# A change to a kernel

A Trainium2 kernel in raw Bass. Each change is traced through the code before it is run; then its result is given, and at the end why.

## The inputs

From the reference program:

~~~python
D_MODEL = 1024
BATCH = 1
SEQ = 512
DEPTH = 2
N_META = 16
S5_WIDTH = 512
S5_GROUP = 16
S5_GROUPS = S5_WIDTH // S5_GROUP
S5_STATE = 64
DT_MIN = 1e-3
DT_MAX = 1e-1
LRU_WIDTH = 512
LRU_HEADS = 8
LRU_HEAD_DIM = LRU_WIDTH // LRU_HEADS
CONV_WIDTH = 4
LRU_C = 8.0
N_BRANCH = 2
D_IN = S5_WIDTH + 2 * LRU_WIDTH + N_BRANCH * D_MODEL
DENSE_FF = 3 * D_MODEL
N_EXPERTS = 8
TOP_K = 2
EXPERT_FF = 3 * D_MODEL // 2
MOE_BLOCK = 256
N_DENSE = (DEPTH + 1) // 2
N_MOE = DEPTH // 2
EPS = 1e-6
kernel_name = "hybrid_s5_rglru_gated_moe_trunk"
~~~

The reference program's inputs, by name, type and shape:

~~~text
x: float32 [1, 512, 1024]
meta_tokens: float32 [16, 1024]
mix_norm: float32 [2, 1024]
w_in: float32 [2, 1024, 3584]
merge_bias: float32 [2, 2048]
s5_lambda_re: float32 [2, 32, 64]
s5_lambda_im: float32 [2, 32, 64]
s5_log_dt: float32 [2, 32]
s5_b_re: float32 [2, 32, 64, 16]
s5_b_im: float32 [2, 32, 64, 16]
s5_c_re: float32 [2, 32, 16, 64]
s5_c_im: float32 [2, 32, 16, 64]
s5_d: float32 [2, 512]
s5_w_glu: float32 [2, 512, 512]
s5_b_glu: float32 [2, 512]
s5_w_proj: float32 [2, 512, 1024]
lru_conv_w: float32 [2, 4, 512]
lru_conv_b: float32 [2, 512]
lru_w_rgate: float32 [2, 8, 64, 64]
lru_b_rgate: float32 [2, 512]
lru_w_igate: float32 [2, 8, 64, 64]
lru_b_igate: float32 [2, 512]
lru_lambda: float32 [2, 512]
lru_w_proj: float32 [2, 512, 1024]
w_out: float32 [2, 1024, 1024]
ffn_norm: float32 [2, 1024]
dense_w_gate: float32 [1, 1024, 3072]
dense_w_up: float32 [1, 1024, 3072]
dense_w_down: float32 [1, 3072, 1024]
router_w: float32 [1, 1024, 8]
router_b: float32 [1, 8]
moe_w_gate: float32 [1, 8, 1024, 1536]
moe_w_up: float32 [1, 8, 1024, 1536]
moe_w_down: float32 [1, 8, 1536, 1024]
final_norm: float32 [1024]
~~~

## The kernel

This version passes the check below. Parts that the changes do not touch are left out, as marked.

~~~python
from contextlib import ExitStack
import concourse.bass as bass
from concourse import mybir
F32 = mybir.dt.float32
F32R = mybir.dt.float32r
ALU = mybir.AluOpType
ACT = mybir.ActivationFunctionType
AX_X = mybir.AxisListType.X
P = 128
D = 1024
DK = D // P
META = 16
T = 512 + META
TH = T // 2
LAYERS = 2
W5 = 512
MT = W5 // P
GROUPS, GC, GS = 32, 16, 64
L = P // GC
NC = T // L
GB = 4
NB = GROUPS // GB
PADW = (2 * L - 1) * GC
SP2 = LAYERS * GROUPS
FF = 1536
FT = FF // P
# ... lines 27 to 32 stand in the diff
RING = 3
U_IN = 28
U_GLU = 2
U_MIX = U_IN + U_GLU + 8 + 8
U_FF = 3 * FT
STEP = 6
UNITS = LAYERS * U_MIX + (2 + EXPERTS) * U_FF
# ... lines 40 to 50 stand in the diff
        def region(nbytes):
            start = cursor[0]
            cursor[0] += (nbytes + 31) // 32 * 32
            return start
        def place(name, shape, dt=F32, at=None):
            n = 4
            for s in shape[1:]:
                n *= s
            if at is None:
                start = region(n)
            else:
                start = at[0]
                at[0] += (n + 31) // 32 * 32
                assert at[0] <= at[1], name
            return nc.alloc_sbuf_tensor_at(name, shape, dt, offset=start)
# ... lines 66 to 68 left out
        def sem(name):
            return ctx.enter_context(nc.semaphore(name))
        H = shared(4 * 2 * DK * T)
        h = H()
# ... lines 73 to 78 stand in the diff
        wh = [place(f"wh{i}", [P, UNIT], F32R) for i in range(RING)]
        wl = [place(f"wl{i}", [P, UNIT], F32R) for i in range(RING)]
        FFR = shared(4 * 2 * FT * T)
        f = FFR()
# ... lines 83 to 110 left out
        by = place("by", [P, GB, GC], at=f)
# ... lines 112 to 116 left out
        LR = shared(4 * (14 * T + T + 3 + 8))
# ... lines 118 to 122 left out
        th = place("th", [P, 2, T], at=f)
        xpad = place("xpad", [P, T + 3], at=f)
        uperm = place("uperm", [P, MT, L, NC], at=[LR()[0] + 4 * 8 * T, LR()[1]])
# ... lines 126 to 137 stand in the diff
        ys = place("ys", [P, 2, GB, NC])
        rs = place("rs", [P, T], at=[LR()[0] + 4 * 8 * T, LR()[1]])
        cols = place("cols", [P, NCOL])
# ... lines 141 to 151 left out
        ones = place("ones", [P, P])
        ident = place("ident", [P, P])
# ... lines 154 to 156 left out
        lg = place("lg", [P, TB, EXPERTS])
        cmp1 = place("cmp1", [P, TB, EXPERTS, EXPERTS], at=[UU()[0], UU()[1]])
        cmp2 = place("cmp2", [P, TB, EXPERTS, EXPERTS], at=[UU()[0] + 4 * TB * 64, UU()[1]])
        rank = place("rank", [P, TB, EXPERTS])
# ... lines 161 to 167 stand in the diff
        raw_landed = [sem(f"raw_landed{i}") for i in range(RING)]
        hi_ready = [sem(f"hi_ready{i}") for i in range(RING)]
        lo_ready = [sem(f"lo_ready{i}") for i in range(RING)]
        unit_done = [sem(f"unit_done{i}") for i in range(RING)]
        acc_free = [sem(f"acc_free{i}") for i in range(2)]
        x_landed, small_landed = sem("x_landed"), sem("small_landed")
        const_ready = sem("const_ready")
        hs_ready, sq_ready, ss_ready, rms_ready = sem("hs_ready"), sem("sq_ready"), sem("ss_ready"), sem("rms_ready")
        hn_ready, xh_ready, xl_ready = sem("hn_ready"), sem("xh_ready"), sem("xl_ready")
# ... lines 177 to 183 left out
        gates_ready = sem("gates_ready")
        pb_landed = [sem("pb_landed0"), sem("pb_landed1")]
        wg_landed = sem("wg_landed")
        m1t_ready, tab_ready, c_ready = sem("m1t_ready"), sem("tab_ready"), sem("c_ready")
        p1_done, p2_done, p3_done = sem("p1_done"), sem("p2_done"), sem("p3_done")
        m_act, m_dve, m2_ready, rot_ready = sem("m_act"), sem("m_dve"), sem("m2_ready"), sem("rot_ready")
        ys_ready, y_out, y_in = sem("ys_ready"), [sem("y_out0"), sem("y_out1")], sem("y_in")
        y1_ready, y1h_ready, y1l_ready = sem("y1_ready"), sem("y1h_ready"), sem("y1l_ready")
# ... lines 192 to 202 stand in the diff
        def use(u, more=0):
            return u % RING, u // RING + more
        def halves(x):
# ... lines 206 to 212 left out
        ff_u = [U_MIX, 2 * U_MIX + 2 * U_FF]
        ff_acc = [ACC_MIX, 2 * ACC_MIX + 2 * ACC_FF]
        ff_e0 = [0, 2]
        ff_n = [2, EXPERTS]
        hs_at_norm = [0, 8, 24, 32, 96]
        def slot_of(k):
            return divmod(k - 4, 3) if k >= 4 else (None, None)
        KIND = [("u", m) for m in range(MT)]
# ... lines 221 to 224 left out
        def _(sp):
            sp.dma_start(cols[:, :], cols_d).then_inc(small_landed, 16)
            for m in range(DK):
                sp.dma_start(hs[:, m, :], xT[:, m, :]).then_inc(x_landed, 16)
            for u in range(RING):
                sp.dma_start(raw[u][:, :], W[u, :, :]).then_inc(raw_landed[u], 16)
            with sp.Fori(1, UNITS // RING) as it:
                for s in range(RING):
                    sp.wait_ge(lo_ready[s], it)
                    sp.dma_start(raw[s][:, :], W[it * RING + s, :, :]).then_inc(raw_landed[s], 16)
            for u in range(UNITS // RING * RING, UNITS):
# ... lines 236 to 245 stand in the diff
            chain = [0]
            def link(ins):
                chain[0] += 1
                ins.then_inc(pool_chain, 1)
                pool.wait_ge(pool_chain, chain[0])
            def tt(out, a, b, op):
                link(g.tensor_tensor(out, a, b, op))
# ... lines 253 to 307 left out
            for k in range(1, 7):
                ar, ai = sqr[:, k - 1, :], sqi[:, k - 1, :]
                tt(t1, ar, ar, ALU.mult)
                tt(t2, ai, ai, ALU.mult)
                tt(t3, ar, ai, ALU.mult)
                tt(sqr[:, k, :], t1, t2, ALU.subtract)
# ... lines 314 to 319 stand in the diff
                for b in range(2):
                    pool.dma_start(pbuf[:, b, :, :], s5m[l, b, :, :, :]).then_inc(pb_landed[b], 16)
                link(g.memset(m1t[:, :, L * GC:PADW], 0.0))
# ... lines 323 to 325 left out
                for b in range(NB):
# ... lines 327 to 366 left out
                    for i in range(1, 7):
# ... lines 368 to 378 left out
                        last = g.tensor_tensor(sinT[:, :, k:k + n], z2, z4, ALU.add)
                        if i < 6:
                            link(last)
# ... lines 382 to 390 stand in the diff
            chain = [0]
            def link(ins):
                chain[0] += 1
                ins.then_inc(act_chain, 1)
                act.wait_ge(act_chain, chain[0])
            def split_hi(u, more=0):
                if isinstance(u, int) and isinstance(more, int) and u + RING * more >= UNITS:
                    return
                s, n = use(u, more)
                act.wait_ge(raw_landed[s], n * 16 + 16)
                if u >= RING:
                    act.wait_ge(unit_done[s], n)
                a.activation(wh[s][:, :], raw[s][:, :], ACT.Copy).then_inc(hi_ready[s], 1)
            def arrived(u, more=0):
                s, n = use(u, more)
                act.wait_ge(unit_done[s], n + 1)
            def norm(i):
                for m in range(DK):
                    if i == 0:
                        act.wait_ge(x_landed, 16 * DK)
                    else:
                        act.wait_ge(hs_ready, hs_at_norm[i] - DK + m + 1)
                    a.activation(hn[:, m, :], hs[:, m, :], ACT.Square).then_inc(sq_ready, 1)
# ... lines 414 to 420 stand in the diff
                    a.activation(xh[:, m, :], hn[:, m, :], ACT.Copy).then_inc(xh_ready, 1)
            def lru_pair(l, q):
                n = l * 2 + q
# ... lines 424 to 560 left out
            def down(u0, e, last):
                more = e * (U_FF // RING)
                for j in range(FT):
                    if not (last and j >= FT - 2):
                        split_hi(u0 + 2 * FT + j + 2, more)
# ... lines 566 to 580 left out
            for l in range(LAYERS):
                if l:
                    for m in range(DK):
                        act.wait_ge(hs_ready, hs_at_norm[2] - DK + m + 1)
                    act.dma_start(hs_d, hs[:, :, :]).then_inc(hs_saved, 16)
# ... lines 586 to 607 stand in the diff
            chain = [0]
            def link(ins):
                chain[0] += 1
                ins.then_inc(dve_chain, 1)
                dve.wait_ge(dve_chain, chain[0])
            def tt(out, a, b, op):
                return v.tensor_tensor(out, a, b, op)
            def split_lo(u, more=0):
                if isinstance(u, int) and isinstance(more, int) and u + RING * more >= UNITS:
                    return
                s, n = use(u, more)
                dve.wait_ge(hi_ready[s], n + 1)
                tt(wl[s][:, :], raw[s][:, :], wh[s][:, :].bitcast(F32), ALU.subtract).then_inc(lo_ready[s], 1)
            def arrived(u, more=0):
# ... lines 622 to 644 stand in the diff
                w = lambda k: col("conv_w", l, 4 * k + m)
                if n == 0:
                    dve.wait_ge(c_ready, 1)
                dve.wait_ge(acc_free[0], mix_acc[l] + 2 + m + 1)
                link(v.tensor_scalar(xc[:, m, :], xpad[:, 0:T], w(0), col("conv_b", l, m), ALU.mult, ALU.add))
                for k in range(1, 4):
                    last = v.scalar_tensor_tensor(out=xc[:, m, :], in0=xpad[:, k:k + T], scalar=w(k),
# ... lines 652 to 775 left out
            def expert(l, u0, e, e_all):
                with dve.Fori(0, 2 * FT // STEP) as it:
                    more = e * (U_FF // RING) + it * (STEP // RING)
                    for i in range(STEP // 2):
# ... lines 780 to 782 left out
                        split_lo(u + 3, more)
                        arrived(u + 1, more)
                        uses = e * ACC_FF + it * (STEP // 2) + (i + ff_acc[l] + 1)
# ... lines 786 to 795 stand in the diff
            def down(l, u0, e, e_all, last):
                more = e * (U_FF // RING)
                for j in range(FT):
# ... lines 799 to 859 left out
            for l in range(LAYERS):
                if l:
                    norm(2)
                    mixer(1)
                    norm(3)
                    k = slice(0, TOK)
# ... lines 866 to 872 stand in the diff
                    tt(cmp1[k], other, mine, ALU.is_gt)
                    link(tt(cmp2[k], other, mine, ALU.is_equal))
# ... lines 875 to 880 stand in the diff
                    link(v.reduce_max(v2[k], gtmp[k], AX_X))
                    tt(v2[k], v2[k], v1[k], ALU.subtract).then_inc(d_ready, 1)
                    dve.wait_ge(ex_ready, 1)
# ... lines 884 to 902 stand in the diff
            def free(s, n):
                if not isinstance(n, int) or n > 0:
                    pe.wait_ge(acc_free[s], n)
            def unit(u, jobs, more=0):
                s, n = use(u, more)
                pe.wait_ge(lo_ready[s], n + 1)
                for k, a, hi, lo, first, last in jobs:
                    w_hi, w_lo = (x[s][:, k * P:(k + 1) * P] for x in (wh, wl))
# ... lines 911 to 916 left out
            def norm(i):
                if i == 0:
                    pe.wait_ge(const_ready, 1)
                for m in range(DK):
                    pe.wait_ge(sq_ready, i * DK + m + 1)
                    for b in range(2):
                        ins = mm(side[:, b, 0:TH], ones[:, :], hn[:, m, b * TH:(b + 1) * TH],
                                 start=m == 0, stop=m == DK - 1)
                ins.then_inc(ss_ready, 1)
# ... lines 926 to 1016 left out
            def down(l, u0, e, e_all):
                more = e * (U_FF // RING)
                for q in range(FT // 3):
                    tiles = [(2 * q + i, k) for i in range(2) for k in range(FT)]
                    for j in range(3):
                        jobs = []
                        for p, (m, k) in enumerate(tiles[8 * j:8 * j + 8]):
                            jobs.append((p, m % 2, fh[:, k, :], fl[:, k, :], k == 0, k == FT - 1))
                        pe.wait_ge(fl_ready, e_all * FT + (8 if q == 0 and j == 0 else FT))
                        for m, k in tiles[8 * j:8 * j + 8]:
                            if k == 0:
                                free(m % 2, e * ACC_FF + (ff_acc[l] + FT + q))
                        unit(u0 + 2 * FT + 3 * q + j, jobs, more)
# ... lines 1030 to 1032 left out
            for l in range(LAYERS):
                if l:
                    norm(2)
# ... lines 1036 to 1054 stand in the diff
                    down(l, ff_u[l], e, e + ff_e0[l])
# ... lines 1056 to 1065 stand in the diff
    return DK * (1, 4)[l]
def xl_mix_end(l):
    return xh_at_mix(l) + DK
def layout(inputs):
    import numpy as np
    a = {k: np.asarray(v) for k, v in inputs.items()}
    arrays = {}
    x = np.concatenate([a["meta_tokens"], a["x"][0]], axis=0)
    tiles = lambda v: np.moveaxis(v.reshape(-1, P, *v.shape[1:]), 0, 1)
    arrays["xT"] = tiles(x.T)
    W = np.empty((UNITS, P, UNIT), np.float32)
    at = [0]
# ... lines 1078 to 1086 left out
        put(np.stack([g, u], axis=1).reshape(-1, P, P))
# ... lines 1088 to 1104 left out
                ffn(a["moe_w_gate"][0, e], a["moe_w_up"][0, e], a["moe_w_down"][0, e])
    assert at[0] == UNITS
    arrays["W"] = W
# ... lines 1108 to 1115 stand in the diff
    cols[:, c:c + LAYERS * n] = np.tile(a["s5_d"].reshape(SP2, GC).T, (L, 1))
    arrays["cols"] = cols
    lam = [np.tile(a[k].reshape(SP2, GS).T, (2, 1)) for k in ("s5_lambda_re", "s5_lambda_im")]
# ... lines 1119 to 1123 left out
    m = np.stack(both, axis=2).reshape(LAYERS, P, 4, NB, GB * GC)
    arrays["s5m"] = m.transpose(0, 3, 1, 2, 4)
    wr, wi = (a[k].reshape(LAYERS, MT, P, LRU_WB).transpose(0, 2, 1, 3) for k in ("lru_w_rgate", "lru_w_igate"))
# ... lines 1127 to 1132 stand in the diff
    from concourse import bacc
    from concourse.bass_utils import run_bass_kernel_spmd
# ... lines 1135 to 1144 stand in the diff
~~~

## The check

Each version is built for the chip and then run in the instruction-level simulator with its race detector on. The run must end, and the outputs must be finite and agree with the reference within bounds. A version can fail by a data race, a semaphore race, a deadlock, NaN or inf, wrong values, a read of memory that it has not written, or a refusal by the build. The simulator fills memory that was never written with NaN and refuses most reads of bytes that still belong to an earlier tile.

## Change 1, to the kernel above

~~~diff
--- before.py
+++ after.py
@@ -27,6 +27,13 @@
 EXPERTS = 8
 TOK = 88
 TB = T // TOK
+S = 216
+SH = S // 2
+QMAX = -(-T // S) - 1
+EXTRA = 2 * T // S
+SLOTS = (EXPERTS + EXTRA) * S
+ZROWS = 8
+U32 = mybir.dt.uint32
 EPS = 1e-6
 LRU_C = 8.0
 UNIT = 8 * P
@@ -40,11 +47,11 @@
 ACC_MIX, ACC_FF = 28, 16
 COLS, _at = {}, 0
 for _name, _n in (("mix_norm", 8), ("ffn_norm", 8), ("merge_bias", 16), ("conv_w", 16), ("conv_b", 4),
-                  ("b_r", 4), ("b_i", 4), ("lam", 4), ("b_glu", 4), ("s5_d", 32), ("final_norm", 4)):
+                  ("b_r", 4), ("b_i", 4), ("lam", 4), ("b_glu", 4), ("s5_d", 32)):
     COLS[_name] = (_at, _n)
     _at += LAYERS * _n
 NCOL = _at
-def build(nc, xT, W, cols_d, s5p, s5m, wg, rw, rb, out, hs_d, u_d, y_d, g_d):
+def build(nc, xT, W, cols_d, s5p, s5m, wg, rw, rb, fg, out, hs_d, u_d, y_d, xg_d, yg_d):
     ctx = ExitStack()
     with ctx:
         cursor = [16512]
@@ -73,6 +80,7 @@
         hs = place("hs", [P, DK, T], at=h)
         hn = place("hn", [P, DK, T], at=h)
         gates = place("gates", [P, 2 * DK, T], at=H())
+        xh_at = cursor[0]
         xh = place("xh", [P, DK, T], F32R)
         xl = place("xl", [P, DK, T], F32R)
         raw = [place(f"raw{i}", [P, UNIT]) for i in range(RING)]
@@ -126,12 +134,12 @@
         f = LR()
         gt = place("gt", [P, 2, T], at=f)
         ft = place("ft", [P, 2, T], at=f)
-        gbc = place("gbc", [P, EXPERTS, T], at=f)
+        f = [LR()[0] + 4 * 12 * T, LR()[1]]
+        zero = place("zero", [P, D], at=f)
         f = LR()
         pp = {n: place("p_" + n, [P, SP2], at=f) for n in
               ("lr", "li", "ldt", "dt", "ang", "k", "red", "red2", "sin", "cos", "mag", "num", "den",
                "rden", "t1", "t2", "t3")}
-        tri = place("tri", [P, EXPERTS, EXPERTS], at=f)
         UU = shared(4 * GROUPS * NC)
         uu = place("uu", [P, GROUPS, NC], at=UU())
         yt = place("yt", [P, MT, L, NC], at=UU())
@@ -161,7 +169,52 @@
         gate = place("gate", [P, TB, EXPERTS])
         gtmp = place("gtmp", [P, TB, EXPERTS])
         v1, v2, ex, g1, g2 = (place(n, [P, TB]) for n in ("v1", "v2", "ex", "g1", "g2"))
-        gT = place("gT", [EXPERTS, T], at=LR())
+        idx = place("idx", [P, 2, TB], U32)
+        tab = place("tab", [P, EXTRA + 1], U32)
+        ssq = place("ssq", [P, TB])
+        f = [xh_at, xh_at + 4 * 2 * DK * T]
+        hn_tok = place("hn_tok", [TOK, TB, D], at=f)
+        f = [xh_at, xh_at + 4 * 2 * DK * T]
+        xgh = place("xgh", [P, DK, S], F32R, at=f)
+        xgl = place("xgl", [P, DK, S], F32R, at=f)
+        f = FFR()
+        fgh = place("fgh", [P, FT, S], F32R, at=f)
+        fgl = place("fgl", [P, FT, S], F32R, at=f)
+        hs_tok = place("hs_tok", [TOK, TB, D], at=f)
+        gmb = place("gmb", [TOK, D], at=f)
+        f = LR()
+        tri = place("tri", [P, EXPERTS, EXPERTS], at=f)
+        tris = place("tris", [P, TOK], at=f)
+        sel1 = place("sel1", [P, TB, EXPERTS], at=f)
+        sel2 = place("sel2", [P, TB, EXPERTS], at=f)
+        mask = place("mask", [P, TB, EXPERTS], at=f)
+        off = place("off", [P, TB + 1, EXPERTS], at=f)
+        pos = place("pos", [P, TB, EXPERTS], at=f)
+        qq = place("qq", [P, TB, EXPERTS], at=f)
+        big = place("big", [P, TB, EXPERTS], at=f)
+        slot = place("slot", [P, TB, EXPERTS], at=f)
+        ev, oneE, extra, incl, ebase, xtmp = (place(n, [P, EXPERTS], at=f) for n in
+                                              ("ev", "oneE", "extra", "incl", "ebase", "xtmp"))
+        iv = place("iv", [P, EXTRA], at=f)
+        oneI = place("oneI", [P, EXTRA], at=f)
+        in1 = place("in1", [P, EXTRA, EXPERTS], at=f)
+        in2 = place("in2", [P, EXTRA, EXPERTS], at=f)
+        tabf = place("tabf", [P, EXTRA + 1], at=f)
+        sf = place("sf", [P, 2, TB], at=f)
+        f = [LR()[0] + 4 * 3 * T, LR()[1]]
+        gx = place("gx", [P, S], at=f)
+        fx = place("fx", [P, S], at=f)
+        xt = place("xt", [SH, 2, D], at=f)
+        f = H()
+        f[0] += 4 * DK * T
+        y_t = place("y_t", [P, DK, S], at=f)
+        ytok = place("ytok", [SH, 2, D], at=f)
+        f = H()
+        ya = place("ya", [TOK, 2, D], at=f)
+        yb = place("yb", [TOK, 2, D], at=f)
+        f = [xh_at, xh_at + 4 * 2 * DK * T]
+        ot = place("ot", [TOK, 2, D], at=f)
+        sqt = place("sqt", [TOK, D], at=f)
         assert cursor[0] <= nc.sbuf_usable_end
         acc = ctx.enter_context(nc.psum_tensor("acc", [P, 2, 2, 512], F32))
         side = ctx.enter_context(nc.psum_tensor("side", [P, 4, 512], F32))
@@ -192,11 +245,19 @@
         sg_ready, y2_ready, y2h_ready, y2l_ready = sem("sg_ready"), sem("y2_ready"), sem("y2h_ready"), sem("y2l_ready")
         mg_ready = sem("mg_ready")
         g_ready, f_ready, fh_ready, fl_ready = sem("g_ready"), sem("f_ready"), sem("fh_ready"), sem("fl_ready")
-        lg_done, gate_ready, gT_done, gT_ready, g_out, g_in, ex_ready, d_ready = (
-            sem(n) for n in ("lg_done", "gate_ready", "gT_done", "gT_ready", "g_out", "g_in", "ex_ready", "d_ready"))
+        lg_done, ex_ready, d_ready, mask_ready, pos_done, slot_ready, tab_ready2 = (
+            sem(n) for n in ("lg_done", "ex_ready", "d_ready", "mask_ready", "pos_done", "slot_ready", "table_ready"))
+        zero_set, zeroed, tok_done, hn_tok_ready, hs_tok_ready, scattered, gm_landed = (
+            sem(n) for n in ("zero_set", "zeroed", "tok_done", "hn_tok_ready", "hs_tok_ready", "scattered", "gm_landed"))
+        xt_landed, xt_read, xgh_ready, xgl_ready = (sem(n) for n in ("xt_landed", "xt_read", "xgh_ready", "xgl_ready"))
+        fx_ready, fgh_ready, fgl_ready = sem("fx_ready"), sem("fgh_ready"), sem("fgl_ready")
+        y_tr, ytok_ready, y_stored, tail_free = sem("y_tr"), sem("ytok_ready"), sem("y_stored"), sem("tail_free")
+        ya_in, sum_ready, rms2_ready, sq2_ready, ot_ready = (
+            [sem("ya_in0"), sem("ya_in1")], sem("sum_ready"), sem("rms2_ready"), sem("sq2_ready"), sem("ot_ready"))
         out_done = sem("out_done")
         act_chain, dve_chain, pool_chain = sem("act_chain"), sem("dve_chain"), sem("pool_chain")
         block = ctx.enter_context(nc.Block())
+        ZDMAS = -(-SLOTS // P) - (-EXTRA * S // P)
         def col(name, layer, tile):
             at, n = COLS[name]
             return cols[:, at + layer * n + tile:at + layer * n + tile + 1]
@@ -236,10 +297,21 @@
                 s, n = use(u)
                 sp.wait_ge(lo_ready[s], n)
                 sp.dma_start(raw[s][:, :], W[u, :, :]).then_inc(raw_landed[s], 16)
-            for m in range(DK):
-                sp.wait_ge(hn_ready, 4 * DK + m + 1)
-                sp.dma_start(out[:, m, :], hn[:, m, :]).then_inc(out_done, 16)
-            sp.wait_ge(out_done, 16 * DK)
+            sp.wait_ge(tab_ready2, 1)
+            n_extra = sp.value_load(tab[0:1, 0:1], min_val=0, max_val=EXTRA)
+            with sp.If(n_extra > 0):
+                with sp.Fori(0, n_extra) as i:
+                    e = sp.value_load(tab[0:1, bass.ds(i + 1, 1)], min_val=0, max_val=EXPERTS - 1)
+                    with sp.Fori(0, U_FF // RING) as it:
+                        for j in range(RING):
+                            s, n = use(UNITS + j, i * (U_FF // RING) + it)
+                            sp.wait_ge(lo_ready[s], n)
+                            sp.dma_start(raw[s][:, :], W[e * U_FF + it * RING + (ff_u[1] + j), :, :])\
+                              .then_inc(raw_landed[s], 16)
+            for t in range(TB):
+                sp.wait_ge(ot_ready, t + 1)
+                sp.dma_start(out[t * TOK:(t + 1) * TOK, :], ot[:, t % 2, :]).then_inc(out_done, 16)
+            sp.wait_ge(out_done, 16 * TB)
         @block.gpsimd
         def _(pool):
             g = nc.gpsimd
@@ -314,6 +386,15 @@
                 tt(sqi[:, k, :], t3, t3, ALU.add)
             for l in range(LAYERS):
                 if l:
+                    pool.wait_ge(hs_ready, hs_at_norm[1])
+                    link(g.memset(zero[:, :], 0.0))
+                    for z in range(0, SLOTS, P):
+                        n = min(P, SLOTS - z)
+                        pool.dma_start(xg_d[z:z + n, :], zero[0:n, :]).then_inc(zeroed, 16)
+                    for z in range(EXPERTS * S, SLOTS, P):
+                        n = min(P, SLOTS - z)
+                        pool.dma_start(yg_d[z:z + n, :], zero[0:n, :]).then_inc(zeroed, 16)
+                    pool.wait_ge(zeroed, ZDMAS * 16)
                     pool.wait_ge(hs_ready, hs_at_norm[2])
                 for r in range(2):
                     pool.dma_start(gw[:, r, :, :], wg[l, :, r, :, :]).then_inc(wg_landed, 16)
@@ -382,9 +463,41 @@
                     last.then_inc(tab_ready, 1)
                     pool.wait_ge(tab_ready, done + 1)
             pool.wait_ge(xl_ready, 5 * DK)
+            pool.dma_start(gmb[:, :], fg).then_inc(gm_landed, 16)
+            link(g.memset(tris[:, :], 1.0))
+            link(g.affine_select(out=tris[:, :], in_=tris[:, :], compare_op=ALU.is_gt, fill=0.0, base=0,
+                                 pattern=[[1, TOK]], channel_multiplier=-1))
             link(g.memset(tri[:, :, :], 1.0))
             g.affine_select(out=tri[:, :, :], in_=tri[:, :, :], compare_op=ALU.is_gt, fill=0.0, base=0,
                             pattern=[[1, EXPERTS], [-1, EXPERTS]], channel_multiplier=0).then_inc(const_ready, 1)
+            pool.wait_ge(zeroed, ZDMAS * 16)
+            pool.wait_ge(slot_ready, 1)
+            for t in range(TB):
+                pool.wait_ge(hn_tok_ready, t + 1)
+                for k in range(2):
+                    pool.indirect_dma_start(xg_d, bass.IndirectOffsetOnAxis(ap=idx[0:TOK, k, t:t + 1], axis=0),
+                                            hn_tok[:, t, :], None).then_inc(scattered, 16)
+            pool.wait_ge(scattered, 2 * TB * 16)
+            def rows(d, b):
+                return d[bass.ds(b * S, S), :].rearrange("(h p) c -> p h c", h=2)
+            pool.dma_start(xt[:, :, :], xg_d[0:S, :].rearrange("(h p) c -> p h c", h=2)).then_inc(xt_landed, 16)
+            with pool.Fori(1, EXPERTS) as b:
+                pool.wait_ge(xt_read, b)
+                pool.dma_start(xt[:, :, :], rows(xg_d, b)).then_inc(xt_landed, 16)
+            pool.wait_ge(tab_ready2, 1)
+            n_extra = pool.value_load(tab[0:1, 0:1], min_val=0, max_val=EXTRA)
+            with pool.If(n_extra > 0):
+                with pool.Fori(0, n_extra) as i:
+                    pool.wait_ge(xt_read, i + EXPERTS)
+                    pool.dma_start(xt[:, :, :], rows(xg_d, i + EXPERTS)).then_inc(xt_landed, 16)
+            pool.wait_ge(y_stored, (n_extra + (EXPERTS + 1)) * 16)
+            for t in range(TB):
+                if t >= 2:
+                    pool.wait_ge(sum_ready, t - 1)
+                for k, dst in ((0, ya), (1, yb)):
+                    pool.indirect_dma_start(dst[:, t % 2, :], None, yg_d,
+                                            bass.IndirectOffsetOnAxis(ap=idx[0:TOK, k, t:t + 1], axis=0))\
+                        .then_inc(ya_in[t % 2], 16)
         @block.scalar
         def _(act):
             a = nc.scalar
@@ -414,7 +527,7 @@
                 act.wait_ge(ss_ready, i + 1)
                 link(a.activation(halves(rs[:, :]), side[:, 0:2, 0:TH], ACT.Copy, scale=1.0 / D))
                 a.activation(rs[:, :], rs[:, :], ACT.Sqrt, bias=EPS).then_inc(rms_ready, 1)
-                if i == 4:
+                if i == 3:
                     return
                 for m in range(DK):
                     act.wait_ge(hn_ready, i * DK + m + 1)
@@ -586,22 +699,76 @@
                     norm(2)
                     mixer(1)
                     norm(3)
-                    act.wait_ge(d_ready, 1)
-                    a.activation(ex[0:TOK, :], v2[0:TOK, :], ACT.Exp).then_inc(ex_ready, 1)
-                    act.wait_ge(gT_done, 1)
-                    for i in range(2):
-                        link(a.activation(gT[:, i * TH:(i + 1) * TH], side[0:EXPERTS, 1 + i, 0:TH], ACT.Copy))
-                    act.dma_start(g_d, gT[:, :]).then_inc(g_out, 16)
-                    act.wait_ge(g_out, 16)
-                    act.wait_ge(mg_ready, 2 * DK)
-                    act.dma_start(gbc[:, :, :], g_d.partition_broadcast(P)).then_inc(g_in, 16)
+                    continue
                 with act.Fori(0, ff_n[l] - 1) as e:
                     expert(l, ff_u[l], e, e + ff_e0[l])
                     down(ff_u[l], e, False)
                 e = ff_n[l] - 1
                 expert(l, ff_u[l], e, e + ff_e0[l])
-                down(ff_u[l], e, l == LAYERS - 1)
-            norm(4)
+                down(ff_u[l], e, False)
+            act.wait_ge(mg_ready, 2 * DK)
+            act.wait_ge(d_ready, 1)
+            a.activation(ex[0:TOK, :], v2[0:TOK, :], ACT.Exp).then_inc(ex_ready, 1)
+            for t in range(TB):
+                act.wait_ge(tok_done, t + 1)
+                a.activation(hn_tok[:, t, :].rearrange("p (b c) -> p b c", b=2), side[0:TOK, 0:2, :],
+                             ACT.Copy).then_inc(hn_tok_ready, 1)
+            a.nop().then_inc(y_stored, 16)
+            def gather_hi(b):
+                act.wait_ge(xt_read, b + 1)
+                for c in range(4):
+                    a.activation(xgh[:, 2 * c:2 * c + 2, :], side[:, c, 0:2 * S].rearrange("p (m s) -> p m s", m=2),
+                                 ACT.Copy).then_inc(xgh_ready, 1)
+            def moe_block(b, nxt, ahead):
+                more, u0 = b * (U_FF // RING), ff_u[1]
+                def hi(i, extra=0):
+                    if ahead or i < U_FF:
+                        split_hi(u0 + i, more + extra)
+                with act.Fori(0, 2 * FT // STEP) as it:
+                    inner = it * (STEP // RING)
+                    for i in range(STEP // 2):
+                        m = it * (STEP // 2) + i
+                        split_hi(u0 + 2 * i + 2, more + inner)
+                        arrived(u0 + 2 * i, more + inner)
+                        a.activation(gx[:, :], acc[:, 0, 0, 0:S], ACT.Silu).then_inc(acc_free[0], 1)
+                        split_hi(u0 + 2 * i + 3, more + inner)
+                        act.wait_ge(fx_ready, b * FT + m + 1)
+                        a.activation(fgh[:, m, :], fx[:, :], ACT.Copy).then_inc(fgh_ready, 1)
+                for j in range(FT):
+                    hi(2 * FT + j + 2)
+                    if j == 1 and nxt:
+                        gather_hi(b + 1)
+                    if j in (7, FT - 1):
+                        rows_back(b, 0 if j == 7 else 1)
+            def rows_back(b, c):
+                act.wait_ge(y_tr, 2 * b + c + 1)
+                if c == 0:
+                    act.wait_ge(y_stored, b * 16 + 16)
+                a.activation(ytok[:, :, c * 512:(c + 1) * 512], side[0:SH, 2 * c:2 * c + 2, :],
+                             ACT.Copy).then_inc(ytok_ready, 1)
+                if c == 1:
+                    act.wait_ge(ytok_ready, 2 * b + 2)
+                    act.dma_start(yg_d[bass.ds(b * S, S), :].rearrange("(h p) c -> p h c", h=2),
+                                  ytok[:, :, :]).then_inc(y_stored, 16)
+            gather_hi(0)
+            with act.Fori(0, EXPERTS - 1) as b:
+                moe_block(b, True, True)
+            moe_block(EXPERTS - 1, False, False)
+            act.wait_ge(tab_ready2, 1)
+            n_extra = act.value_load(tab[0:1, 0:1], min_val=0, max_val=EXTRA)
+            with act.If(n_extra > 0):
+                with act.Fori(0, n_extra) as i:
+                    b = i + EXPERTS
+                    for j in range(2):
+                        split_hi(ff_u[1] + j, b * (U_FF // RING))
+                    gather_hi(b)
+                    moe_block(b, False, False)
+            for t in range(TB):
+                act.wait_ge(sum_ready, t + 1)
+                a.activation(sqt[:, :], hs_tok[:, t, :], ACT.Square, accum_out=ssq[0:TOK, t:t + 1]).then_inc(sq2_ready, 1)
+                act.wait_ge(sq2_ready, t + 1)
+                a.activation(ssq[0:TOK, t:t + 1], ssq[0:TOK, t:t + 1], ACT.Sqrt, scale=1.0 / D, bias=EPS)\
+                    .then_inc(rms2_ready, 1)
         @block.vector
         def _(dve):
             v = nc.vector
@@ -622,23 +789,19 @@
                 s, n = use(u, more)
                 dve.wait_ge(unit_done[s], n + 1)
             def norm(i):
-                name, layer = (("mix_norm", 0), ("ffn_norm", 0), ("mix_norm", 1), ("ffn_norm", 1), ("final_norm", 0))[i]
+                name, layer = (("mix_norm", 0), ("ffn_norm", 0), ("mix_norm", 1), ("ffn_norm", 1))[i]
                 dve.wait_ge(rms_ready, i + 1)
                 link(v.reciprocal(rs[:, :], rs[:, :]))
                 def lower(m):
                     dve.wait_ge(xh_ready, xh_at_norm(i) + m + 1)
                     tt(xl[:, m, :], hn[:, m, :], xh[:, m, :].bitcast(F32), ALU.subtract).then_inc(xl_ready, 1)
                 for m in range(DK):
-                    if i < 4:
-                        g = col(name, layer, m)
-                    else:
-                        at = COLS["final_norm"][0]
-                        g = cols[:, at + m:at + m + 1]
+                    g = col(name, layer, m)
                     v.scalar_tensor_tensor(out=hn[:, m, :], in0=hs[:, m, :], scalar=g, in1=rs[:, :],
                                            op0=ALU.mult, op1=ALU.mult).then_inc(hn_ready, 1)
-                    if m and i < 4:
+                    if m and i < 3:
                         lower(m - 1)
-                if i < 4:
+                if i < 3:
                     lower(DK - 1)
             def conv(l, m):
                 n = l * MT + m
@@ -786,10 +949,7 @@
                         dve.wait_ge(acc_free[0], uses)
                         tt(halves(ft[:, 0, :]), halves(gt[:, 0, :]), acc[:, 1, :, 0:TH], ALU.mult).then_inc(acc_free[1], 1)
                         dve.wait_ge(acc_free[1], uses)
-                        if l:
-                            tt(ft[:, 0, :], ft[:, 0, :], gbc[:, e, :], ALU.mult).then_inc(f_ready, 1)
-                        else:
-                            v.nop().then_inc(f_ready, 1)
+                        v.nop().then_inc(f_ready, 1)
                         dve.wait_ge(fh_ready, e_all * FT + m + 1)
                         tt(fl[:, m, :], ft[:, 0, :], fh[:, m, :].bitcast(F32), ALU.subtract).then_inc(fl_ready, 1)
                         dve.wait_ge(fl_ready, e_all * FT + m + 1)
@@ -866,7 +1026,7 @@
                     dve.wait_ge(lg_done, 1)
                     dve.wait_ge(const_ready, 4)
                     w3, w4 = [TOK, TB, EXPERTS], [TOK, TB, EXPERTS, EXPERTS]
-                    link(tt(lg[k, :, :], side[k, 0, 0:TB * EXPERTS].rearrange("p (t e) -> p t e", t=TB),
+                    link(tt(lg[k, :, :], acc[k, 0, 0, 0:TB * EXPERTS].rearrange("p (t e) -> p t e", t=TB),
                             rbs[k, :].unsqueeze(1).to_broadcast(w3), ALU.add))
                     mine = lg[k, :, :].unsqueeze(3).to_broadcast(w4)
                     other = lg[k, :, :].unsqueeze(2).to_broadcast(w4)
@@ -875,6 +1035,9 @@
                     link(tt(cmp2[k], cmp2[k], tri[k].unsqueeze(1).to_broadcast(w4), ALU.mult))
                     link(tt(cmp1[k], cmp1[k], cmp2[k], ALU.add))
                     link(v.reduce_sum(rank[k], cmp1[k], AX_X))
+                    v.tensor_scalar(sel1[k], rank[k], 0.0, 0.0, ALU.is_equal, ALU.add)
+                    link(v.tensor_scalar(sel2[k], rank[k], 1.0, 0.0, ALU.is_equal, ALU.add))
+                    tt(mask[k], sel1[k], sel2[k], ALU.add).then_inc(mask_ready, 1)
                     v.reduce_max(v1[k], lg[k], AX_X)
                     link(v.tensor_scalar(gtmp[k], rank[k], 0.0, -1e30, ALU.is_equal, ALU.mult))
                     link(tt(gtmp[k], gtmp[k], lg[k], ALU.add))
@@ -884,19 +1047,123 @@
                     link(v.tensor_scalar(g1[k], ex[k], 1.0, 0.0, ALU.add, ALU.add))
                     link(v.reciprocal(g1[k], g1[k]))
                     link(tt(g2[k], g1[k], ex[k], ALU.mult))
-                    v.tensor_scalar(gate[k], rank[k], 0.0, 0.0, ALU.is_equal, ALU.add)
-                    link(v.tensor_scalar(gtmp[k], rank[k], 1.0, 0.0, ALU.is_equal, ALU.add))
-                    tt(gate[k], gate[k], g1[k].unsqueeze(2).to_broadcast(w3), ALU.mult)
-                    link(tt(gtmp[k], gtmp[k], g2[k].unsqueeze(2).to_broadcast(w3), ALU.mult))
-                    tt(gate[k], gate[k], gtmp[k], ALU.add).then_inc(gate_ready, 1)
-                    dve.wait_ge(g_in, 16)
+                    continue
                 with dve.Fori(0, ff_n[l] - 1) as e:
                     expert(l, ff_u[l], e, e + ff_e0[l])
                     down(l, ff_u[l], e, e + ff_e0[l], False)
                 e = ff_n[l] - 1
                 expert(l, ff_u[l], e, e + ff_e0[l])
-                down(l, ff_u[l], e, e + ff_e0[l], l == LAYERS - 1)
-            norm(4)
+                down(l, ff_u[l], e, e + ff_e0[l], False)
+            for t in range(TB):
+                dve.wait_ge(tok_done, t + 1)
+                v.tensor_copy(hs_tok[:, t, :].rearrange("p (b c) -> p b c", b=2), side[0:TOK, 2:4, :])\
+                    .then_inc(hs_tok_ready, 1)
+            w8, wi = [TOK, TB, EXPERTS], [TOK, EXTRA, EXPERTS]
+            v.memset(oneE[k], 1.0)
+            v.memset(oneI[k], 1.0)
+            link(v.memset(off[k, 0, :], 0.0))
+            v.tensor_tensor_scan(ev[k], oneE[k], oneE[k], -1.0, ALU.mult, ALU.add)
+            link(v.tensor_tensor_scan(iv[k], oneI[k], oneI[k], -1.0, ALU.mult, ALU.add))
+            dve.wait_ge(pos_done, 1)
+            counts = acc[k, 1, 1, 0:TB * EXPERTS].rearrange("p (t e) -> p t e", t=TB)
+            for t in range(TB):
+                link(tt(off[k, t + 1, :], off[k, t, :], counts[:, t, :], ALU.add))
+            before = acc[k, 1, 0, 0:TB * EXPERTS].rearrange("p (t e) -> p t e", t=TB)
+            link(tt(pos[k], before, off[k, 0:TB, :], ALU.add))
+            def steps(out, tmp, x):
+                link(v.tensor_scalar(out, x, float(S), 0.0, ALU.is_ge, ALU.add))
+                for q in range(2, QMAX + 1):
+                    link(v.tensor_scalar(tmp, x, float(q * S), 0.0, ALU.is_ge, ALU.add))
+                    link(tt(out, out, tmp, ALU.add))
+            link(v.tensor_scalar(xtmp[k], off[k, TB, :], 1.0, 0.0, ALU.subtract, ALU.add))
+            steps(extra[k], ebase[k], xtmp[k])
+            link(v.tensor_tensor_scan(incl[k], oneE[k], extra[k], 0.0, ALU.mult, ALU.add))
+            link(tt(ebase[k], incl[k], extra[k], ALU.subtract))
+            steps(qq[k], slot[k], pos[k])
+            link(v.tensor_scalar(big[k], pos[k], float(S), 0.0, ALU.is_ge, ALU.add))
+            link(tt(xtmp[k], ebase[k], ev[k], ALU.subtract))
+            link(v.tensor_scalar(xtmp[k], xtmp[k], float(EXPERTS - 1), 0.0, ALU.add, ALU.add))
+            link(tt(slot[k], qq[k], xtmp[k].unsqueeze(1).to_broadcast(w8), ALU.add))
+            link(tt(slot[k], slot[k], big[k], ALU.mult))
+            link(tt(slot[k], slot[k], ev[k].unsqueeze(1).to_broadcast(w8), ALU.add))
+            link(tt(slot[k], slot[k], qq[k], ALU.subtract))
+            link(v.scalar_tensor_tensor(out=slot[k].rearrange("p t e -> p (t e)"),
+                                        in0=slot[k].rearrange("p t e -> p (t e)"), scalar=float(S),
+                                        in1=pos[k].rearrange("p t e -> p (t e)"), op0=ALU.mult, op1=ALU.add))
+            tt(qq[k], slot[k], sel1[k], ALU.mult)
+            link(tt(big[k], slot[k], sel2[k], ALU.mult))
+            v.reduce_sum(sf[k, 0, :], qq[k], AX_X)
+            link(v.reduce_sum(sf[k, 1, :], big[k], AX_X))
+            v.tensor_copy(idx[k], sf[k]).then_inc(slot_ready, 1)
+            ib = iv[k].unsqueeze(2).to_broadcast(wi)
+            tt(in1[k], ib, ebase[k].unsqueeze(1).to_broadcast(wi), ALU.is_ge)
+            link(tt(in2[k], ib, incl[k].unsqueeze(1).to_broadcast(wi), ALU.is_lt))
+            link(tt(in1[k], in1[k], in2[k], ALU.mult))
+            link(tt(in1[k], in1[k], ev[k].unsqueeze(1).to_broadcast(wi), ALU.mult))
+            v.tensor_copy(tabf[k, 0:1], incl[k, EXPERTS - 1:EXPERTS])
+            link(v.reduce_sum(tabf[k, 1:EXTRA + 1], in1[k], AX_X))
+            v.tensor_copy(tab[k], tabf[k]).then_inc(tab_ready2, 1)
+            def gather_lo(b):
+                for c in range(4):
+                    dve.wait_ge(xgh_ready, b * 4 + c + 1)
+                    tt(xgl[:, 2 * c:2 * c + 2, :], side[:, c, 0:2 * S].rearrange("p (m s) -> p m s", m=2),
+                       xgh[:, 2 * c:2 * c + 2, :].bitcast(F32), ALU.subtract).then_inc(xgl_ready, 1)
+            def moe_block(b, nxt, ahead):
+                more, u0 = b * (U_FF // RING), ff_u[1]
+                with dve.Fori(0, 2 * FT // STEP) as it:
+                    inner = it * (STEP // RING)
+                    for i in range(STEP // 2):
+                        m = it * (STEP // 2) + i
+                        split_lo(u0 + 2 * i + 2, more + inner)
+                        split_lo(u0 + 2 * i + 3, more + inner)
+                        arrived(u0 + 2 * i + 1, more + inner)
+                        uses = b * ACC_FF + it * (STEP // 2) + (i + ff_acc[1] + 1)
+                        dve.wait_ge(acc_free[0], uses)
+                        tt(fx[:, :], gx[:, :], acc[:, 1, 0, 0:S], ALU.mult).then_inc(acc_free[1], 1)
+                        dve.wait_ge(acc_free[1], uses)
+                        v.nop().then_inc(fx_ready, 1)
+                        dve.wait_ge(fgh_ready, b * FT + m + 1)
+                        tt(fgl[:, m, :], fx[:, :], fgh[:, m, :].bitcast(F32), ALU.subtract).then_inc(fgl_ready, 1)
+                        dve.wait_ge(fgl_ready, b * FT + m + 1)
+                for j in range(FT):
+                    if ahead or j < FT - 2:
+                        split_lo(u0 + 2 * FT + j + 2, more)
+                    if j % 3:
+                        m = 2 * (j // 3) + (j % 3 - 1)
+                        arrived(u0 + 2 * FT + j, more)
+                        v.tensor_copy(y_t[:, m, :], acc[:, m % 2, 0, 0:S]).then_inc(acc_free[m % 2], 1)
+                    if j == 1 and nxt:
+                        gather_lo(b + 1)
+            gather_lo(0)
+            with dve.Fori(0, EXPERTS - 1) as b:
+                moe_block(b, True, True)
+            moe_block(EXPERTS - 1, False, False)
+            dve.wait_ge(tab_ready2, 1)
+            n_extra = dve.value_load(tab[0:1, 0:1], min_val=0, max_val=EXTRA)
+            with dve.If(n_extra > 0):
+                with dve.Fori(0, n_extra) as i:
+                    b = i + EXPERTS
+                    for j in range(2):
+                        split_lo(ff_u[1] + j, b * (U_FF // RING))
+                    gather_lo(b)
+                    moe_block(b, False, False)
+            dve.wait_ge(gm_landed, 16)
+            def normed(t):
+                dve.wait_ge(rms2_ready, t + 1)
+                link(v.reciprocal(ssq[k, t:t + 1], ssq[k, t:t + 1]))
+                if t >= 2:
+                    dve.wait_ge(out_done, 16 * (t - 1))
+                v.scalar_tensor_tensor(out=ot[:, t % 2, :], in0=hs_tok[:, t, :], scalar=ssq[k, t:t + 1],
+                                       in1=gmb[:, :], op0=ALU.mult, op1=ALU.mult).then_inc(ot_ready, 1)
+            for t in range(TB):
+                dve.wait_ge(ya_in[t % 2], 32 * (t // 2 + 1))
+                link(v.scalar_tensor_tensor(out=hs_tok[:, t, :], in0=ya[:, t % 2, :], scalar=g1[k, t:t + 1],
+                                            in1=hs_tok[:, t, :], op0=ALU.mult, op1=ALU.add))
+                v.scalar_tensor_tensor(out=hs_tok[:, t, :], in0=yb[:, t % 2, :], scalar=g2[k, t:t + 1],
+                                       in1=hs_tok[:, t, :], op0=ALU.mult, op1=ALU.add).then_inc(sum_ready, 1)
+                if t:
+                    normed(t - 1)
+            normed(TB - 1)
         @block.tensor
         def _(pe):
             mm = nc.tensor.matmul
@@ -1036,19 +1303,28 @@
                     mixer(1)
                     norm(3)
                     pe.wait_ge(hn_ready, 4 * DK)
-                    pe.wait_ge(rms_ready, 4)
                     pe.wait_ge(prep_pool, 16 * 5)
                     for t in range(TB):
                         for k in range(DK):
-                            ins = mm(side[0:TOK, 0, t * EXPERTS:(t + 1) * EXPERTS], hn[:, k, t * TOK:(t + 1) * TOK],
+                            ins = mm(acc[0:TOK, 0, 0, t * EXPERTS:(t + 1) * EXPERTS], hn[:, k, t * TOK:(t + 1) * TOK],
                                      rws[:, k, :], start=k == 0, stop=k == DK - 1)
                     ins.then_inc(lg_done, 1)
-                    pe.wait_ge(gate_ready, 1)
                     for t in range(TB):
-                        at = t % 3 * TOK
-                        ins = mm(side[0:EXPERTS, 1 + t // 3, at:at + TOK], gate[0:TOK, t, :], ident[0:TOK, 0:TOK],
-                                 start=True, stop=True)
-                    ins.then_inc(gT_done, 1)
+                        if t:
+                            pe.wait_ge(hn_tok_ready, t)
+                            pe.wait_ge(hs_tok_ready, t)
+                        if t == 1:
+                            pe.wait_ge(mask_ready, 1)
+                            sel = mask[0:TOK, :, :].rearrange("p t e -> p (t e)")
+                            mm(acc[0:TOK, 1, 0, 0:TB * EXPERTS], tris[0:TOK, :], sel, start=True, stop=True)
+                            mm(acc[0:TOK, 1, 1, 0:TB * EXPERTS], ones[0:TOK, 0:TOK], sel, start=True, stop=True)\
+                                .then_inc(pos_done, 1)
+                        for src, bank in ((hn, 0), (hs, 2)):
+                            for m in range(DK):
+                                ins = nc.tensor.transpose(side[0:TOK, bank + m // 4, m % 4 * P:(m % 4 + 1) * P],
+                                                          src[:, m, t * TOK:(t + 1) * TOK], ident[:, :])
+                        ins.then_inc(tok_done, 1)
+                    continue
                 pe.wait_ge(xl_ready, xl_at_norm(2 * l + 1) + DK)
                 with pe.Fori(0, ff_n[l] - 1) as e:
                     expert(l, ff_u[l], e, e + ff_e0[l])
@@ -1056,10 +1332,74 @@
                 e = ff_n[l] - 1
                 expert(l, ff_u[l], e, e + ff_e0[l])
                 down(l, ff_u[l], e, e + ff_e0[l])
-            norm(4)
+            def slot_unit(u, jobs, more):
+                s, n = use(u, more)
+                pe.wait_ge(lo_ready[s], n + 1)
+                for k, a, hi, lo, first, last in jobs:
+                    w_hi, w_lo = (x[s][:, k * P:(k + 1) * P] for x in (wh, wl))
+                    mm(acc[:, a, 0, 0:S], w_hi, hi, start=first, stop=False)
+                    mm(acc[:, a, 0, 0:S], w_hi, lo, start=False, stop=False)
+                    ins = mm(acc[:, a, 0, 0:S], w_lo, hi, start=False, stop=last)
+                ins.then_inc(unit_done[s], 1)
+            def turn_rows(b):
+                pe.wait_ge(xt_landed, b * 16 + 16)
+                for m in range(DK):
+                    for h in range(2):
+                        at = m % 2 * S + h * SH
+                        ins = nc.tensor.transpose(side[:, m // 2, at:at + SH], xt[:, h, m * P:(m + 1) * P],
+                                                  ident[0:SH, 0:SH])
+                ins.then_inc(xt_read, 1)
+            def moe_block(b, nxt):
+                more, u0 = b * (U_FF // RING), ff_u[1]
+                pe.wait_ge(xgl_ready, b * 4 + 4)
+                with pe.Fori(0, 2 * FT // STEP) as it:
+                    inner = it * (STEP // RING)
+                    for i in range(STEP):
+                        if i % 2 == 0:
+                            free(0, b * ACC_FF + it * (STEP // 2) + (i // 2 + ff_acc[1]))
+                        else:
+                            pe.wait_ge(acc_free[1], b * ACC_FF + it * (STEP // 2) + (i // 2 + ff_acc[1]))
+                        slot_unit(u0 + i, [(k, i % 2, xgh[:, k, :], xgl[:, k, :], k == 0, k == DK - 1)
+                                           for k in range(DK)], more + inner)
+                for q in range(FT // 3):
+                    tiles = [(2 * q + i, k) for i in range(2) for k in range(FT)]
+                    for j in range(3):
+                        pe.wait_ge(fgl_ready, b * FT + (8 if q == 0 and j == 0 else FT))
+                        here = tiles[8 * j:8 * j + 8]
+                        for m, k in here:
+                            if k == 0:
+                                free(m % 2, b * ACC_FF + (ff_acc[1] + FT + q))
+                        slot_unit(u0 + 2 * FT + 3 * q + j,
+                                  [(p, m % 2, fgh[:, k, :], fgl[:, k, :], k == 0, k == FT - 1)
+                                   for p, (m, k) in enumerate(here)], more)
+                        if q == 0 and j == 1 and nxt:
+                            turn_rows(b + 1)
+                        if 3 * q + j in (7, FT - 1):
+                            c = 0 if 3 * q + j == 7 else 1
+                            pe.wait_ge(xgl_ready, b * 4 + (8 if nxt else 4))
+                            for i in range(2):
+                                pe.wait_ge(acc_free[i], b * ACC_FF + (ff_acc[1] + FT + 2 * c + 2))
+                            for h in range(2):
+                                for m in range(4):
+                                    ins = nc.tensor.transpose(side[0:SH, 2 * c + h, m * P:(m + 1) * P],
+                                                              y_t[:, 4 * c + m, h * SH:(h + 1) * SH], ident[:, :])
+                            ins.then_inc(y_tr, 1)
+            turn_rows_first = lambda: (pe.wait_ge(hn_tok_ready, TB), pe.wait_ge(hs_tok_ready, TB), turn_rows(0))
+            turn_rows_first()
+            with pe.Fori(0, EXPERTS - 1) as b:
+                moe_block(b, True)
+            moe_block(EXPERTS - 1, False)
+            pe.wait_ge(tab_ready2, 1)
+            n_extra = pe.value_load(tab[0:1, 0:1], min_val=0, max_val=EXTRA)
+            with pe.If(n_extra > 0):
+                with pe.Fori(0, n_extra) as i:
+                    b = i + EXPERTS
+                    pe.wait_ge(ytok_ready, b * 2)
+                    turn_rows(b)
+                    moe_block(b, False)
 LRU_WB = 64
 def xh_at_norm(i):
-    return DK * (0, 2, 3, 5)[i]
+    return DK * (0, 2, 3)[i]
 def xl_at_norm(i):
     return xh_at_norm(i)
 def xh_at_mix(l):
@@ -1108,8 +1448,7 @@
     cols = np.empty((P, NCOL), np.float32)
     for name, key in (("mix_norm", "mix_norm"), ("ffn_norm", "ffn_norm"), ("merge_bias", "merge_bias"),
                       ("conv_w", "lru_conv_w"), ("conv_b", "lru_conv_b"), ("b_r", "lru_b_rgate"),
-                      ("b_i", "lru_b_igate"), ("lam", "lru_lambda"), ("b_glu", "s5_b_glu"),
-                      ("final_norm", "final_norm")):
+                      ("b_i", "lru_b_igate"), ("lam", "lru_lambda"), ("b_glu", "s5_b_glu")):
         c, n = COLS[name]
         cols[:, c:c + LAYERS * n] = a[key].reshape(-1, P).T
     c, n = COLS["s5_d"]
@@ -1127,6 +1466,7 @@
     arrays["wg"] = np.stack([wr, wi], axis=2)
     arrays["rw"] = tiles(a["router_w"][0])
     arrays["rb"] = np.broadcast_to(a["router_b"], (P, EXPERTS))
+    arrays["fg"] = np.broadcast_to(a["final_norm"], (TOK, D))
     return {"in_" + k: np.ascontiguousarray(v) for k, v in arrays.items()}
 def kernel(**inputs):
     import numpy as np
@@ -1135,10 +1475,10 @@
     arrays = layout(inputs)
     nc = bacc.Bacc("TRN2", target_bir_lowering=False, num_devices=1)
     args = [nc.dram_tensor(k, v.shape, F32, kind="ExternalInput").ap() for k, v in arrays.items()]
-    out = nc.dram_tensor("out_0", (P, DK, T), F32, kind="ExternalOutput").ap()
+    out = nc.dram_tensor("out_0", (T, D), F32, kind="ExternalOutput").ap()
     scratch = [nc.dram_tensor(n, s, F32).ap() for n, s in
                (("hs_d", (P, DK, T)), ("u_d", (GROUPS, GC, L, NC)), ("y_d", (GROUPS, GC, L, NC)),
-                ("g_d", (EXPERTS, T)))]
+                ("xg_d", (SLOTS, D)), ("yg_d", (SLOTS, D)))]
     build(nc, *args, out, *scratch)
     r = run_bass_kernel_spmd(nc, [arrays], core_ids=[0]).results[0]["out_0"]
-    return np.ascontiguousarray(np.moveaxis(r, 1, 0).reshape(D, T).T[None, META:])
+    return np.ascontiguousarray(r[None, META:])
~~~

### Trace

1. The diff, hunk by hunk.
- Constants: S=216, SH=108, QMAX=2, EXTRA=1056//216=4, SLOTS=2592.
- `build` arguments and columns: `fg`, `xg_d`, `yg_d` in; `final_norm` columns out.
- SBUF: `zero`, `tri`, `tris`, routing tiles, `gx`, `fx`, `xt` in LR; `hn_tok`, `xgh`, `xgl`, `ot`, `sqt` over xh/xl; `fgh`, `fgl`, `hs_tok`, `gmb` in FFR; `y_t`, `ytok`, `ya`, `yb` in H.
- Semaphores: about thirty new names, `ya_in` as a pair, `out_done` single.
- SP: extra weight loads, six output DMAs.
- Pool: zero fill, scatter, block loads, final gathers.
- ACT and DVE: no norm(4), routing, `moe_block`, final norm.
- PE: logits in acc, prefix matmuls, transposes, block matmuls.
- Host: row-major output.

2. Space in the overlays. LR holds 4*(15*528+11)=31724 bytes. The routing tiles sum to about 2.8 KB, below `gx` at 6336; `gx`, `fx`, `xt` end at 6336+864+864+8192=16256, below `rs` at 16896; `zero` ends at 29440. FFR has 50688 bytes: 10368+10368+24576+4096=49408. H upper half: 6912+8192=15104 of 16896. H lower half: 16384 of 16896. `hn_tok` is 24576 of 33792. All fit.

3. Are the weight counts right past UNITS? UNITS=92+360=452, and ff_u[1]=92+72=164. Block b starts at 164+36b, so b=7 ends at 451 and b=8 starts at 452. `use(UNITS + j, ...)` gives (2,150), (0,151), (1,151). PE for b=8, unit 0: 164%3=2, 54+96=150. They agree. In the last static block `hi` stops at i<36, and the extra block splits units 0 and 1 itself. Closed.

4. Zero fill. ZDMAS = 21+7 = 28; the loops issue ceil(2592/128)=21 and ceil(864/128)=7. Pool waits 448 before the scatter. The memset of `zero` waits for `hs_at_norm[1]`=8, the end of mixer 0. Whether layer 1's LRU buffers at 12T and above are touched before pool passes this depends on left-out placements and mixer lines; undecided.

5. Slot arithmetic. `tris` keeps t-s>0, so the matmul is a strict prefix count, and `off` adds the earlier tiles' counts. `ev` scans from -1 to 0..7. For big=1 the block is ebase+q-1+8, then `slot` subtracts q, multiplies by 216 and adds pos, which gives block*216+(pos-216q). For big=0 it is e*216+pos. At most two experts can hold 528 rows each, two extra blocks each, four in all = EXTRA. Closed.

6. Logits and prefix in acc. PE writes acc[.,0,0] after `pe.wait_ge(hn_ready, 4 * DK)`; DVE reaches it only after `rms_ready` 4, so the removed wait is implied. PE's writes to acc[.,1,0] and acc[.,1,1] follow `mask_ready`, after DVE's read of the logits. The first block matmuls wait `xgl_ready` 4, after DVE has read the counts in link-ed instructions. Closed.

7. Does `xgh` overwrite `hn_tok` under the scatter? `gather_hi(0)` waits `xt_read` 1, PE waits `xt_landed` 16, and that DMA is issued after `pool.wait_ge(scattered, 2 * TB * 16)`. A full total over all twelve DMAs is sound. Closed.

8. acc_free. Each block gives 12 uses of each side plus four down tiles per side, 16 = ACC_FF. The transposes for c=0 need FT+2, given by m=0..3 at j=5; c=1 needs FT+4, given by j=11. ACT issues `hi` before waiting in `rows_back`, so unit 31's successor splits are not held. No cycle.

9. side banks. `gather_hi` reads bank c, and `gather_lo` reads bank c only after `xgh_ready`, when ACT is at c+1. PE's return transposes wait `xgl_ready` b*4+8 where `nxt` is true, b*4+4 otherwise. PE's `turn_rows(b + 1)` is behind `fgl_ready` b*FT+12, which needs ACT's fgh of block b, after `rows_back(b - 1, 1)`. The extra path waits `ytok_ready`, b*2. Closed.

10. y_stored. The ACT nop gives 16; block b's first `rows_back` waits b*16+16, so only one store is in flight. Pool's final wait is (n_extra+9)*16, the nop plus all blocks. The mix of nop and DMA on one semaphore is unusual, but each threshold needs every increment issued so far. Closed by that count.

11. ya_in. Tiles t and t+1 use different semaphores; tile t waits 32*(t//2+1), both gathers of that parity. The gathers of t+2 are issued after `sum_ready` t+1, so after tile t's wait has passed. Two gathers in flight on one semaphore are waited for as a full total. Closed.

12. out_done. SP runs
`sp.wait_ge(ot_ready, t + 1)` then `sp.dma_start(out[...], ot[:, t % 2, :]).then_inc(out_done, 16)`
and does not wait between DMAs. DVE, in `normed(t)`:
`if t >= 2: dve.wait_ge(out_done, 16 * (t - 1))`, then writes `ot[:, t % 2, :]`.
Question: does 16*(t-1) prove that the DMA of tile t-2 finished reading?
By hand: normed(0) writes ot[0], ot_ready=1, DMA 0 issued. normed(1) has no wait, writes ot[1], ot_ready=2, DMA 1 issued. normed(2) waits out_done>=16 and overwrites ot[0]. DMA 0 and DMA 1 may both be in flight, 32 increments outstanding. The value 16 can be, say, 9 from DMA 0 and 7 from DMA 1.
Middle trip, t=3: wait 32 with DMAs 1 and 2 possibly in flight. Last, t=5: wait 64 with DMAs 3 and 4.
The Trainium skill, in DMA: Bandwidth & Descriptors, says that up to 16 engines post their increments independently, that completion is not FIFO per issuing engine, and that two DMAs in flight on one semaphore let a wait pass before the earlier one has finished. Its remedy is one semaphore per in-flight slot.

13. Is there some other line that keeps DMA 1 from being issued before DMA 0 completes? DVE between normed(1) and normed(2) waits `ya_in[1]` for tile 3; none of the `ya_in`, `sum_ready`, `rms2_ready` increments up to normed(2) depends on `out_done`. SP's only wait on it is the final 96. Nothing orders the two. The same kernel splits `pb_landed`, `y_out` and `ya_in` by parity; `out_done` is not split. The former use had a single total wait of 16*DK, which was sound; the new intermediate wait is not.

14. Final norm otherwise. ACT writes `ssq` with accum_out, waits `sq2_ready`, takes the root, and DVE reciprocates after `rms2_ready` t+1. `gmb` is waited for through `gm_landed`. The operands are in SBUF with 88 partitions. Closed.

15. Weighing. The routing, counts and overlays that can be traced hold. One fault follows from printed lines: the threshold on `out_done` can be met by increments of different DMAs, on every run through t=2. The overwrite of `ot[0]` under DMA 0 would be its consequence, but the ambiguous wait comes first. The `zero` overlay stays only possible. The forecast is a semaphore race.

Verdict before the run: it fails with a semaphore race (chance of passing: 13 in 100).

### Result

The version failed with a semaphore race.

~~~text
SemaphoreRace: DVE (I-6423) waits for semaphore $205 out_done >= 16, which can be met by SP (I-329) (incremented it to 16) and also by SP (I-331) (incremented it to 32): on hardware the wait may pass after either.
~~~

## Trying a fix

Step 12 found it: `out_done >= 16` is the wait in `normed(2)`, and I-329 and I-331 are the DMAs of tiles 0 and 1. So that the wait for tile `t - 2` counts increments of that slot alone, `out_done` is split by parity, like `ya_in`.

~~~diff
--- before.py
+++ after.py
@@ -255,5 +255,5 @@
         ya_in, sum_ready, rms2_ready, sq2_ready, ot_ready = (
             [sem("ya_in0"), sem("ya_in1")], sem("sum_ready"), sem("rms2_ready"), sem("sq2_ready"), sem("ot_ready"))
-        out_done = sem("out_done")
+        out_done = [sem("out_done0"), sem("out_done1")]
         act_chain, dve_chain, pool_chain = sem("act_chain"), sem("dve_chain"), sem("pool_chain")
         block = ctx.enter_context(nc.Block())
@@ -311,6 +311,7 @@
             for t in range(TB):
                 sp.wait_ge(ot_ready, t + 1)
-                sp.dma_start(out[t * TOK:(t + 1) * TOK, :], ot[:, t % 2, :]).then_inc(out_done, 16)
-            sp.wait_ge(out_done, 16 * TB)
+                sp.dma_start(out[t * TOK:(t + 1) * TOK, :], ot[:, t % 2, :]).then_inc(out_done[t % 2], 16)
+            for i in range(2):
+                sp.wait_ge(out_done[i], 16 * (TB // 2))
         @block.gpsimd
         def _(pool):
@@ -1153,5 +1154,5 @@
                 link(v.reciprocal(ssq[k, t:t + 1], ssq[k, t:t + 1]))
                 if t >= 2:
-                    dve.wait_ge(out_done, 16 * (t - 1))
+                    dve.wait_ge(out_done[t % 2], 16 * (t // 2))
                 v.scalar_tensor_tensor(out=ot[:, t % 2, :], in0=hs_tok[:, t, :], scalar=ssq[k, t:t + 1],
                                        in1=gmb[:, :], op0=ALU.mult, op1=ALU.mult).then_inc(ot_ready, 1)
~~~

For t = 2 to 5 the waits become 16, 16, 32, 32 on the slot's own semaphore. The next DMA there is issued only after the tile written behind that wait, so no foreign increment can fill it. TB is 6, so each slot ends at 48. One more semaphore is taken, near number 205 of 256. What remains is a fault hidden so far, in the `zero` overlay or in the values; a pass is more likely. Chance of passing: 80 in 100.

The patched version passed the check.

The run confirms the repair under the check, and by the printed code it cures the fault; it was not run on a chip. The four edits belong to one split and were tested together. No part of the change is given up: two output DMAs may still be in flight, one per slot. The patch takes one more semaphore and one more wait on SP. Six increments of 16 remain, three on each semaphore, as SP's last waits of 48 require. The four edits cover every printed use of `out_done` in the changed kernel.

## Why change 1 failed

The deciding rule is in the Trainium skill, in DMA: Bandwidth & Descriptors: a DMA's 16 is a sum of separate increments, so two DMAs in flight on one semaphore can fill a threshold meant for the first.

A chip could be harmed too (not run): the wait may pass while DMA 0 still reads `ot[0]`, and output rows could then be taken from tile 2. In the printed lines before change 1, `out_done` had only the full wait `16 * DK`, which no partial count could meet.

The trace in hindsight. The forecast of a semaphore race was right. Steps 12 and 13 decided it, and they hold: the first splits the 16 as "9 from DMA 0 and 7 from DMA 1", the second finds nothing else ordering the DMAs. The recount gives waits of 16, 32 and 64 at t=2, 3 and 5, as stated.

Step 4 left the `zero` overlay open because lines it depends on are left out. The patched version keeps that overlay unchanged, so the check does not object to it. Step 13's parity split of `y_out` rests on a declaration whose uses are left out.

To carry over. When a change adds an intermediate wait on a DMA semaphore, look at each DMA on that semaphore that the wait does not count. Its increments are harmless if they are ordered after the wait, or after the increments that the wait counts. If they are ordered after neither, the threshold does not prove that the counted DMAs finished.
